# A change to a kernel

A Trainium2 kernel in raw Bass. Each change is traced through the code before it is run; then its result is given, and at the end why.

## The inputs

From the reference program:

~~~python
D_MODEL = 1024
BATCH = 1
SEQ = 256
DEPTH = 2
N_MIXERS = 2
ROPE_THETA = 500000.0
ROT_DIM = 16
Q_BLOCK = 128
NORM_EPS = 1e-6
NEG_INF = -1e30
DA_HEAD_DIM = 64
DA_V_DIM = 2 * DA_HEAD_DIM
DA_HEADS = D_MODEL // DA_V_DIM
NSA_HEAD_DIM = 64
NSA_HEADS = D_MODEL // NSA_HEAD_DIM
NSA_KV_GROUPS = 2
NSA_HEADS_PER_GROUP = NSA_HEADS // NSA_KV_GROUPS
NSA_CMP_BLOCK = 32
NSA_CMP_STRIDE = 16
NSA_CMP_HIDDEN = 4 * NSA_HEAD_DIM
NSA_SEL_BLOCK = 64
NSA_TOP_N = 16
NSA_WINDOW = 512
NSA_FORCE = 1e4
NSA_IN_DIM = NSA_HEADS * NSA_HEAD_DIM + 6 * NSA_KV_GROUPS * NSA_HEAD_DIM + 3 * NSA_HEADS
MOE_GROUPS = 4
MOE_EXPERTS_PER_GROUP = 8
MOE_EXPERTS = MOE_GROUPS * MOE_EXPERTS_PER_GROUP
MOE_TOP_K = 2
MOE_HIDDEN = D_MODEL // 4
GRID_W = 64
ROPE_THETA_2 = 10000.0
EPS = 1e-6
PLE_DIM = 256
MLA_HEADS = 8
MLA_Q_LORA = 256
MLA_KV_LORA = 128
MLA_NOPE = 64
MLA_ROPE = 32
MLA_V = 64
GLA_HEADS = 4
GLA_DK = 64
GLA_DV = 128
GLA_GATE_RANK = 16
GLA_GATE_NORM = 16.0
GLA_CHUNK = 64
def setup_inputs(seed=0):
    out = dict(first_inputs(seed))
    for name, value in second_inputs(seed + 1).items():
        if name != "x":
            out[name + "_2"] = value
    return out
def setup_inputs(seed=0):
    import zlib
    import numpy as np
    out = dict(_drawn_inputs(seed))
    spreads = {}
    factors = {'diff_lambda': 6.576,
     'diff_subln_g': 3.99,
     'nsa_cmp_pos': 8.0,
     'nsa_cmp_b1': 8.0,
     'moe_b_group': 8.0,
     'moe_b_expert': 6.658,
     'mla_q_norm_2': 8.0,
     'mla_kv_norm_2': 8.0,
     'gla_gate_w_fwd_2': 4.258,
     'gla_gate_b_fwd_2': 8.0,
     'gla_gate_w_bwd_2': 4.289,
     'gla_gate_b_bwd_2': 8.0,
     'gla_norm_2': 8.0,
     'gqa_q_norm_2': 8.0,
     'gqa_k_norm_2': 8.0,
     'ple_gate_b_2': 8.0}
    for name, (base, spread) in spreads.items():
        noise = np.random.default_rng([zlib.crc32(name.encode()), seed]).standard_normal(out[name].shape)
        drawn = base * np.exp(spread * noise) if base else spread * noise
        out[name] = __import__('jax').numpy.asarray(drawn.astype(out[name].dtype))
    for name, factor in factors.items():
        out[name] = (out[name] * factor).astype(out[name].dtype)
    return out
~~~

## The kernel

This version passes the check below. Parts that the changes do not touch are left out, as marked.

~~~python
import itertools
import math
from contextlib import ExitStack
import numpy as np
import concourse.bass as bass
from concourse import mybir
F32 = mybir.dt.float32
BF16 = mybir.dt.bfloat16
I32 = mybir.dt.int32
U32 = mybir.dt.uint32
ALU = mybir.AluOpType
ACT = mybir.ActivationFunctionType
AX = mybir.AxisListType.X
P = 128
T = 256
TT = T // P
# ... lines 17 to 28 left out
E1, TOPK, E1_FF = 32, 2, 256
BLK = 32
E1_BLOCKS = (TOPK * T + E1 * (BLK - 1)) // BLK + 1
E1_GROUPS = E1_BLOCKS // 4
E1_FIXED = (0, 8, 16, 24)
E1_LATER = E1_GROUPS - 1
E1_PLACES = 4 * E1_LATER
# ... lines 36 to 38 left out
PACKED = TOPK * T
assert E1_BLOCKS % 4 == 0 and RING == 12 and E1_FIXED[0] == 0 and PACKED == 4 * P
CONST = {}
def _layout():
    at = 0
    for name, n in (("ident", P), ("ones", P), ("mean", P), ("before", P), ("inv_freq", 1),
                    ("ones64", P), ("rot64", P), ("iota", P), ("slots", P), ("tri_f", P), ("tri_b", P),
                    ("slot_col", E1_GROUPS), ("spill", E1), ("first", E1), ("bump", E1), ("limits", T // BLK), ("step", 1),
                    ("chunk", 4), ("fold", 2 * NCMP), ("cmp_ok", TT * NCMP), ("cmp_bd", 2),
                    ("cos_m", T), ("sin_m", T), ("cos_g", T), ("sin_g", T),
                    ("eighth", 48), ("mod8", C)):
        CONST[name] = (at, n)
        at += n
    return at
# ... lines 53 to 62 left out
def shape_constants():
    c = np.zeros((P, N_CONST), np.float32)
    def put(name, a):
        at, n = CONST[name]
        c[:a.shape[0], at:at + n] = a
    def rotation(size, base, half, parts):
        r = np.zeros((P, P), np.float32)
        for b in range(base, parts, size):
            for i in range(half):
                r[b + half + i, b + i] = -1.0
                r[b + i, b + half + i] = 1.0
# ... lines 74 to 85 left out
    lane = BLK * E1_LATER * (i // BLK) + i % BLK
    fixed = BLK * (E1_AWAY + i // BLK) + i % BLK
    put("slots", np.broadcast_to(fixed.astype(np.float32), (P, P)))
    g = np.arange(E1_GROUPS)
    put("slot_col", np.where(g[None, :] == 0, fixed[:, None], lane[:, None] + BLK * (g[None, :] - 1)).astype(np.float32))
    own = np.array([E1_FIXED.index(e) if e in E1_FIXED else -1 for e in range(E1)])
    put("bump", np.broadcast_to(np.where(own < 0, BLK, 0).astype(np.float32), (P, E1)))
    put("first", np.broadcast_to(np.where(own < 0, -BLK, BLK * (E1_AWAY + own)).astype(np.float32), (P, E1)))
    put("spill", np.broadcast_to(np.where(own < 0, 0, -BLK - BLK * (E1_AWAY + own)).astype(np.float32), (P, E1)))
    limits = np.broadcast_to((BLK * np.arange(T // BLK)).astype(np.float32), (E1, T // BLK)).copy()
    limits[list(E1_FIXED), 0] = 2 * T
    put("limits", limits)
    put("chunk", np.broadcast_to((P * np.arange(4)).astype(np.float32), (P, 4)))
    second = np.append(np.where(own < 0, 0, BLK), 0).astype(np.float32)
# ... lines 100 to 125 left out
def program(nc, A, out):
    ctx = ExitStack()
    with ctx:
        sems = {}
        def S(name):
            if name not in sems:
                sems[name] = ctx.enter_context(nc.semaphore(name))
            return sems[name]
        def sb(name, shape, dt=F32):
            return ctx.enter_context(nc.sbuf_tensor(name, shape, dt))
        ps = ctx.enter_context(nc.psum_tensor("ps", [P, 8, 512], F32))
        ring = sb("ring", [P, RING, SLOT])
        cst = sb("cst", [P, N_CST])
        xT = sb("xT", [P, C, T])
        hT = sb("hT", [P, C, T])
        qT = sb("qT", [P, C, T])
        kT = sb("kT", [P, C, T])
        both = sb("both", [P, 2 * 2048 + BLK])
        vt = both[:, 0:2048]
        yT = both[:, 2048:4096].rearrange("p (c t) -> p c t", c=C)
        oT = sb("oT", [P, C, T])
        sqb = sb("sqb", [P, 1024])
        pb = sb("pb", [P, 2, 512])
        ptb = sb("ptb", [P, 2, 512])
        cosd = sb("cosd", [P, 2, T])
        identb = sb("identb", [P, P], BF16)
        trib = sb("trib", [P, P], BF16)
        colsA = sb("colsA", [P, 3, P])
        rows1b = sb("rows1", [P, 1100])
        rows1 = rows1b[0:1, :]
        wrb = sb("wr", [P, 2 * C * 52])
        gwb = sb("gw", [P, 2, T])
        extra = sb("extra", [P, 1536])
        cpad = extra[:, 1280:1536].rearrange("p (k n) -> p k n", k=C)
        mod = sb("mod", [P, 2, 48])
        modA = sb("modA", [P, 5, C])
        st = sb("st", [P, T])
        pn = sb("pn", [P, 512])
        rtmp = sb("rtmp", [P, 512])
        mx = sb("mx", [P, 2, 16])
        coef = sb("coef", [P, 8])
# ... lines 167 to 172 stand in the diff
        Dg, DAg = Dp[:, :, 0:P], Dp[:, :, P:2 * P]
        Cgb = pn[:, :].rearrange("p (b t) -> p b t", b=2)
        Cg = Cgb[:, 0, :]
        Lp = sb("Lp", [P, 2, TT, 4])
        i8 = sb("i8", [P, 2, TT, 8], U32)
        misc = sb("misc", [P, 64])
# ... lines 179 to 183 left out
        def K(name, parts=P):
            at, n = CONST[name]
            return cst[0:parts, at:at + n]
# ... lines 187 to 189 left out
        h_tokk = oT[:, :, :].rearrange("p c t -> p (c t)").rearrange("p (a k q) -> p a k q", a=TT, k=C)
        packed = both[:, 0:4096].rearrange("p (k s) -> p k s", k=C)
        packed_from = bass.AP(packed.tensor, packed.offset, [list(packed.ap[0]), [PACKED, C], [1, PACKED + BLK]])
        xblk = [hT[:, 4 * b:4 * b + 4, :].rearrange("p c t -> p (c t)").rearrange("p (k s) -> p k s", k=C) for b in range(2)]
# ... lines 194 to 204 left out
        const4 = CONST["slots"][0], CONST["slots"][0] + 512
        assert const4[1] + 512 <= CONST["cos_g"][0]
        guests = [[tiles(yT, 0, 4), tiles(yT, 4, 4)],
                  [tiles(cosd, 0, 2), wrb[:, 0:512], rows1b[:, 0:1024]],
                  [tiles(gwb, 0, 2), rtmp[:, :]] + [cst[:, at:at + 512] for at in const4],
# ... lines 210 to 223 left out
        posi = yT[:, 2, :].bitcast(I32)
# ... lines 225 to 238 left out
        R1, at = {}, 0
        for name, n in (("c", 8), ("final_g", 8), ("ln1_g_2", 16), ("ln1_b_2", 16), ("ln2_g_2", 16),
# ... lines 241 to 243 left out
            R1[name] = (at, n)
            at += n
# ... lines 246 to 278 left out
        def copy_to(*pairs, func=ACT.Copy):
# ... lines 280 to 317 left out
        def twice(dst):
            return [(lambda b, g=g: ps[64 * g:64 * g + 64, b, 0:T], dst[64 * half:64 * half + 64, g, :])
                    for g in range(2) for half in range(2)]
# ... lines 321 to 416 left out
        for tt in range(TT):
# ... lines 418 to 429 left out
        def ple_gate_jobs(layer, pairs):
            for s in pairs:
                def ev(bank, s=s):
                    for a in range(2):
                        c0 = T * (2 * s + a)
                        last = nc.scalar.activation(vt[:, c0:c0 + T], ps[:, bank, T * a:T * a + T], ACT.Sigmoid,
                                                    bias=col("ple_gate_b_2", 8 * layer + 2 * s + a))
# ... lines 437 to 515 left out
        def gathered_gain(m, k):
            if m < 2:
                return turned1[:, 0, k:k + 1], turned1[:, 1, k:k + 1]
            return turned2[:, 0, m - 2, k:k + 1], turned2[:, 1, m - 2, k:k + 1]
# ... lines 520 to 568 left out
        def pn_columns(i, c, tt):
            first = next(b for b in pn_batch if i in b)[0] if i < 8 else 8
            at = 0
            for x in range(first, i):
                at += pns[x][0][0].shape[-1] // T * TT * pns[x][1].shape[-1]
            w = pns[i][1].shape[-1]
            return slice(at + (TT * c + tt) * w, at + (TT * c + tt + 1) * w)
# ... lines 576 to 585 left out
        def step(kind, pairs, rows, first=True, last=True, out=None, scale=64 ** -0.5, coef=None, cmp=None):
            steps.append(dict(kind=kind, pairs=pairs, rows=rows, first=first, last=last, out=out, scale=scale,
# ... lines 588 to 597 left out
        for c in range(4):
            step("mla", [(qT[0:96, h, :], kT[0:96, h, :], [vm[:, tt, h, :] for tt in range(TT)])
                         for h in (2 * c, 2 * c + 1)], half_rows, out=oT[:, c, :], scale=96 ** -0.5)
# ... lines 601 to 612 left out
        for k, xs in st_span.items():
            for i, x in enumerate(xs):
# ... lines 615 to 620 left out
                if x["last"] and (at := i) in ADA_STEP.get(k, ()):
                    a = ADA_X[k] + ADA_STEP[k].index(at)
# ... lines 623 to 640 left out
        def stat(x, what):
            a = ("max", "bias", "sum", "coef").index(what)
            return mx[:, x["n"] % 2, 4 * a:4 * a + 4]
        at = [flat(qT)[:, 1024 * d:1024 * d + 1024].rearrange("p (a n) -> p a n", a=8) for d in range(2)]
# ... lines 645 to 658 left out
        rt_lg = rtv(0, 72, a=TT)
        rt_g8, rt_m8, rt_oh4 = rtv(72, 16, a=TT), rtv(88, 16, a=TT), rtv(104, 8, a=TT)
        rt_le, rt_L = rtv(112, 64, a=TT), rtv(304, 64, a=TT)
        rt_oh = rt[:, 176:304].rearrange("p (b a n) -> p b a n", b=2, a=TT)
        rt_c, rt_e, rt_t8 = rtv(432, 20), rtv(452, 8), rtv(460, 8, 32)
        rt_t8b = rtv(1072, 16)
# ... lines 665 to 679 stand in the diff
        def _(sp):
            for tt in range(TT):
                sp.dma_start(sq[:, 1024 * tt:1024 * tt + 1024], A["x"][0, P * tt:P * tt + P, :]).then_inc(S("x_in"), 16)
            def load(n, dst, src, wait=True):
                if n >= RING:
# ... lines 685 to 724 left out
            def load_experts1(m):
# ... lines 726 to 728 left out
                def fixed(s):
# ... lines 730 to 732 left out
                def block_at(g, j):
                    q = E1_LATER * j + g - 1
                    return (sp.value_load(ids[0:1, 0, q:q + 1], min_val=0, max_val=E1 - 1),
                            sp.value_load(ids[0:1, 1, q:q + 1], min_val=0, max_val=1))
# ... lines 737 to 740 left out
                for s in range(12):
                    fixed(s)
                sp.wait_ge(S("ids_ready"), m + 1)
                for g in range(1, E1_GROUPS):
                    at = [block_at(g, j) for j in range(4)]
                    for s in range(12):
                        routed(g, s, *at[s % 4])
            def load_experts2(l):
# ... lines 749 to 760 left out
                def load_guests(gs):
                    for g in gs:
                        at = 0
                        for piece in guests[g]:
                            n = piece.shape[-1]
                            sp.dma_start(piece, rows(0, GUESTS[g])[:, at:at + n]).then_inc(S(f"guest{guest_batch(g)}"), 16)
                            at += n
                        assert at == SLOT
# ... lines 769 to 794 left out
                for half in range(2):
                    for s in range(44, 48):
                        n, cols = e2_slot[l, E2_GROUPS - 1, s], slice(1024 * half, 1024 * half + 1024)
                        if half == 0:
                            sp.wait_ge(S("slot_used"), n - RING + 1)
                        sp.dma_start(ring[:, n % RING, cols], rows(E2_GROUPS - 1, s)[:, cols])\
                            .then_inc(S(f"slot{n % RING}" if half else "first_halves"), 16)
# ... lines 802 to 828 left out
        def _(pe):
# ... lines 830 to 869 left out
            def pn_sums(b):
                for i in pn_batch[b]:
# ... lines 872 to 874 left out
                    for c in range(n // T):
                        for tt in range(TT):
                            for a in range(len(srcs)):
                                at = n * a + T * c + P * tt
# ... lines 879 to 881 left out
            def pn_spread(i):
# ... lines 883 to 886 left out
                for c in range(n // T):
                    for tt in range(TT):
                        for h in range(w):
                            at, m = pn_columns(i, c, tt).start + h, P // w
# ... lines 891 to 943 left out
            def router_rows(m, bank, c0):
# ... lines 945 to 947 left out
                if m < 2:
                    mmul(ps[:, bank, c0:c0 + 36], K("ones", 1), rows1[0:1, RB0 + 36 * m:RB0 + 36 * m + 36],
                         start=False, stop=True)
                    for k in range(C):
                        r, at = 32 * (k // 2), 16 - 16 * (k % 2)
# ... lines 953 to 1106 left out
            def turn_heads(s):
# ... lines 1108 to 1110 left out
                for h, tt in itertools.product(range(2), range(TT)):
                    at = P * (2 * s + h)
                    last = tr(ps[:, 6 + s % 2, T * h + P * tt:T * h + P * tt + P], h_tok[:, tt, at:at + P])
# ... lines 1114 to 1119 left out
            def route1(m):
                ada_part(ADA_FIRST + ADA_ROUTER[m], ps[:, 0, 0:T])
                idle_products(1, 4)
                sel = rt_sel(E1)
# ... lines 1124 to 1127 left out
                rank_of(sel, E1, m).then_inc(S("rank_mm"), 1)
# ... lines 1129 to 1153 left out
            def gather():
                for k in range(C):
                    for tt in range(TT):
                        last = mmul(ps[:, 4 + k // 4, P * (k % 4):P * (k % 4) + P], h_tokk[:, tt, k, :],
                                    Dg[:, tt, :], start=(tt == 0), stop=(tt == 1))
                    if k % 4 == 3:
                        last.then_inc(S("xg_mm"), 1)
            def experts1(m):
                n0, ff, g0, x0 = slot_moe[m], E1_FF, E1_GROUPS * m, E1_HALVES * m
# ... lines 1163 to 1174 stand in the diff
                            last = mmul(ps[:, bank + k % 4 // 2, T * (k % 2):T * (k % 2) + T], h_tokk[:, tt, k, :],
# ... lines 1176 to 1192 stand in the diff
                                if k == C - 1:
                                    last.then_inc(S("slot_used"), 1)
                def scatter(g):
                    pe.wait_ge(S("e1_C"), g0 + g + 1)
                    for h in range(2):
# ... lines 1198 to 1209 left out
                def down(g):
                    pe.wait_ge(S("e1_hidT"), g0 + g + 1)
                    w = [slot_of(g, 8 + j) for j in range(4)]
                    for c in range(2):
                        for h in range(2):
                            for j in range(4):
                                last = mmul(ps[32 * j:32 * j + 32, 6 + h, :], hidT[:, c, 32 * j:32 * j + 32],
                                            w[j][:, D * c + 512 * h:D * c + 512 * h + 512],
                                            start=(c == 0), stop=(c == 1))
                                if c == 1 and h == 1:
# ... lines 1220 to 1227 stand in the diff
                        pe.wait_ge(S("Lw_ready"), m + 1)
                        for a in range(4):
                            for tt in range(TT):
                                o0 = T * (a % 2) + P * tt
# ... lines 1232 to 1249 stand in the diff
                l = m - 2
                def slot_of(i, s):
                    if i == 0 and s in GUESTS:
                        g = GUESTS.index(s)
                        gs = guest_batches[guest_batch(g)]
                        pe.wait_ge(S(f"guest{guest_batch(g)}"), 16 * sum(len(guests[x]) for x in gs) * (l + 1))
# ... lines 1256 to 1263 left out
                def spread_deviations():
                    for tt in range(TT):
                        for a, x in enumerate((rstd, away)):
                            last = mmul(ps[:, 7, T * a + P * tt:T * a + P * tt + P],
                                        x[:, tt:tt + 1].to_broadcast([P, P]), ident, start=True, stop=True)
# ... lines 1269 to 1287 left out
                def last_rows():
                    for which, name in enumerate(("ln2_g_2", "ln2_b_2")):
                        if which:
                            pe.wait_ge(S("tail_rows"), 1)
                        for c in range(C):
                            last = mmul(ps[:, 4 + c // 4, P * (c % 4):P * (c % 4) + P],
                                        col(name, C + c).to_broadcast([P, P]), ident, start=True, stop=True)
# ... lines 1295 to 1404 left out
            def gla_updates():
                await_need(pe, ("job", ev_gv[1]))
                pe.wait_ge(S("at_ready"), 2)
                for d in range(2):
                    for h in range(4):
                        c, half = h // 2, h % 2
# ... lines 1411 to 1553 left out
        def _(act):
            func = nc.scalar.activation
            chain = [0]
            def link(ins):
                chain[0] += 1
                ins.then_inc(S("act_chain"), 1)
                act.wait_ge(S("act_chain"), chain[0])
            def ada_row(x, bank):
                act.wait_ge(S("slot_used"), ada_slot(ADA_FIRST + x, 3) + 1)
                func(ada_rows[x], ps[:, bank, 0:T], ACT.Copy).then_inc(S("ada_evac"), 1)
# ... lines 1564 to 1573 left out
            def std(n):
                act.wait_ge(S("sq_mm"), plain(n) + 1)
                w = 64 if n else T
                func(st[:, 0:w], ps[:, 2, 0:w], ACT.Sqrt, bias=eps_col, scale=1.0 / D).then_inc(S("std_ready"), 1)
            def gain(n):
# ... lines 1579 to 1581 left out
                for c in range(GAIN_ACT):
                    if c % 2 == 0:
                        act.wait_ge(S("xn_ready"), 4 * scaled(n) + c // 2 + 1)
                    by, add = gain_of(n, c)
                    if add is None:
                        last = func(dst[:, c, :], dst[:, c, :], ACT.Copy, scale=by)
                    else:
                        last = func(dst[:, c, :], dst[:, c, :], ACT.Identity, scale=by, bias=add)
# ... lines 1590 to 1603 left out
            def pn_roots(b):
                act.wait_ge(S("pn_mm"), pn_batch[b][-1] + 1)
                for size in sorted({pns[i][2] for i in pn_batch[b]}):
# ... lines 1607 to 1609 left out
                    last = func(pn[:, cols], ps[:, 7, cols], ACT.Sqrt, bias=eps_col, scale=1.0 / size)
# ... lines 1611 to 1618 left out
            def exps(x):
# ... lines 1620 to 1623 left out
                for tt, cols in enumerate([slice(0, P), slice(P, P + T)] if x["causal"] else
                                          [slice(0, T), slice(T, 2 * T)]):
                    for u in range(2):
                        a = 2 * tt + u
                        last = func(p[:, u, cols], ps[:, b + u, cols], ACT.Exp, bias=stat(x, "bias")[:, a:a + 1],
                                    scale=x["scale"], accum_out=stat(x, "sum")[:, a:a + 1])
                last.then_inc(S("exp_done"), 1)
            def attention(name):
                xs = st_span[name]
                ada = ADA_STEP.get(name, ())
                def move(x):
# ... lines 1635 to 1638 left out
                    if x["kind"] == "diff":
                        last = func(pt[:, 0, 0:384], ps[:, 6 + n % 2, 0:384], ACT.Copy)
                    elif x["causal"]:
                        last = func(pt[:, :, 0:384], ps[:, 6:8, 0:384], ACT.Copy)
                    else:
                        last = func(pt, ps[:, 6:8, :], ACT.Copy)
# ... lines 1645 to 1649 left out
                for i, x in enumerate(xs):
                    if name == "nsa" or i >= 2:
                        exps(x)
                    if name == "nsa" and i == 0:
                        act.wait_ge(S("sc_sub"), 1)
                        for tt in range(TT):
                            last = func(PC[:, tt, :, 0:NCMP], PC[:, tt, :, 0:NCMP], ACT.Exp, scale=0.125)
# ... lines 1657 to 1659 left out
                    if name == "nsa" and i == 2:
                        act.wait_ge(S("pct_mm"), 1)
                        func(PcT.rearrange("p g t -> p (g t)"), ps[:, o_user["pc"] % 2, :], ACT.Copy)\
# ... lines 1663 to 1670 left out
                if name == "diff":
# ... lines 1672 to 1674 left out
                    func(pn[:, 0:16], pn[:, 0:16], ACT.Sqrt, bias=eps_col, scale=1.0 / P).then_inc(S("pn_std"), 1)
# ... lines 1676 to 1678 left out
            def tokens(m, tt):
# ... lines 1680 to 1682 left out
                rows = h_tokk[:, tt].rearrange("p k q -> p q k"), psf(tok_bank(tt), 2).rearrange("p (q k) -> p q k", k=C)
                if m < 2:
                    last = func(*rows, ACT.Copy, scale=rstd[:, tt:tt + 1])
                else:
                    last = func(*rows, ACT.Identity, scale=rstd[:, tt:tt + 1], bias=away[:, tt:tt + 1])
                if tt == 1:
                    last.then_inc(S("tok_ready"), 1)
            def root(m):
                func(misc[:, 54:55], eps_col, ACT.Sqrt)
                act.wait_ge(S("max_ready"), 2 * m + 1)
                func(rstd, mean_var[:, :, 1], ACT.Sqrt, bias=eps_col).then_inc(S("sum_ready"), 1)
                func(misc[:, 57:58], eps_col, ACT.Exp)
            def route1(m):
                root(m)
                act.wait_ge(S("max_ready"), 2 * m + 2)
                for tt in range(TT):
                    last = func(rt_e[:, 4 * tt:4 * tt + 4], rt_lg[:, tt, 0:4], ACT.Exp, bias=rt_c[:, tt:tt + 1],
# ... lines 1700 to 1706 left out
            def route2(m):
                root(m)
                act.wait_ge(S("max_ready"), 2 * m + 2)
                for tt in range(TT):
                    last = func(affL[:, 0, tt, 0:E2], rt_lg[:, tt, 0:E2], ACT.Exp, bias=rt_c[:, tt:tt + 1],
                                accum_out=rt_c[:, 2 + tt:3 + tt])
                last.then_inc(S("sum_ready"), 1)
                tokens(m, 0)
# ... lines 1715 to 1729 stand in the diff
                        last = func(packed[:, k, T * p:T * p + T], ps[:, bank + c // 2, T * (c % 2):T * (c % 2) + T],
                                    ACT.Identity, scale=by, bias=add)
                    last.then_inc(S("e1_xg_ready"), 1)
                def blocks(g):
                    for j in range(4):
                        q = E1_LATER * j + g - 1
# ... lines 1736 to 1752 stand in the diff
                    act.wait_ge(S("slot_used"), n0 + 12 * g + 12)
                    for h in range(2):
                        func(Yg[:, 512 * h:512 * h + 512], ps[:, 6 + h, :], ACT.Copy).then_inc(S(f"e1_Y{h}"), 1)
            def experts2(m):
                l = m - 2
                def gathered(n):
                    for h in range(2):
                        act.wait_ge(S("xg_mm"), 2 * n - 1 + h)
                        for c in range(4):
                            by, add = gathered_gain(m, 4 * h + c)
                            last = func(xg[:, 4 * h + c, :], ps[:, 4 + h, P * c:P * c + P], ACT.Identity,
                                        scale=by, bias=add)
                        last.then_inc(S("xg_ready"), 1)
                gathered(E2_GROUPS * l + 1)
                for i in range(E2_GROUPS):
                    n = E2_GROUPS * l + i + 1
                    act.wait_ge(S("C_mm"), n)
                    func(Cg[:, :], ps[:, 6, 0:T], ACT.Copy).then_inc(S("C_ready"), 1)
                    if i == 1:
                        act.wait_ge(S("p_mm"), l + 1)
                        func(tiles(hT, 2, 2), ps[:, 7, :], ACT.Copy).then_inc(S("pT_ready"), 1)
# ... lines 1774 to 1780 left out
                    if i + 1 < E2_GROUPS:
                        gathered(n + 1)
                    if final(l, i):
                        for which in range(2):
                            act.wait_ge(S("tail_mm"), which + 1)
                            func(tail_rows[which], psf(4, 2), ACT.Copy).then_inc(S("tail_rows"), 1)
                    act.wait_ge(S("slot_used"), e2_slot[l, i, 47] + 1)
                    for h in range(2):
                        func(Yg2[:, 512 * h:512 * h + 512], ps[:, 6 + h, :], ACT.Copy).then_inc(S(f"Y_ready{h}"), 1)
            def gla_gates():
# ... lines 1791 to 1793 left out
                func(lnb[0], lnb[0], ACT.Exp, scale=-1.0)
                link(func(lnb[1], lnb[1], ACT.Exp, scale=-1.0))
                for d in range(2):
                    func(lnb[d], lnb[d], ACT.Ln, bias=1.0).then_inc(S("ln_ready"), 1)
            def gla_decays():
                for d in range(2):
                    act.wait_ge(S("cum_mm"), d + 1)
                    func(gE[d][0], ps[:, 6 + d, :], ACT.Exp, scale=1.0 / 16.0)
                    func(gE[d][1], ps[:, 6 + d, :], ACT.Exp, scale=-1.0 / 16.0).then_inc(S("e_ready"), 1)
                for d in range(2):
                    act.wait_ge(S("diff_ready"), d + 1)
                    func(gE[d][2], gE[d][2], ACT.Exp, scale=1.0 / 16.0).then_inc(S("el_ready"), 1)
# ... lines 1806 to 1821 left out
            for name in ("gqa_q_norm_2", "gqa_k_norm_2"):
                a, _ = R1[name]
                for half in range(2):
                    param(rowsA[a:a + 1, 1, 64 * half:64 * half + 64], A[name])
            param(rowsA[0:32, 2, :], A["nsa_cmp_pos"].rearrange("l a (j e) d -> (l a j) (e d)", e=2))
            act.dma_start(posi, A["positions"].to_broadcast([P, T])).then_inc(S("others"), 16)
# ... lines 1828 to 1831 left out
            for a in range(4):
                func(pair_dst(xT, a), ps[:, a, :], ACT.Copy).then_inc(S("x_turned"), 1)
            squares(0)
            act.wait_ge(S("cols_mm"), 1)
            func(colsA[:, :, :].rearrange("p a n -> p (a n)"), ps[:, 4, 0:384], ACT.Copy).then_inc(S("cols_ready"), 1)
# ... lines 1837 to 1843 left out
            func(ada_rows01, ps[:, 0, :], ACT.Copy).then_inc(S("ada_evac"), 1)
# ... lines 1845 to 1854 left out
            for s in range(4):
                act.wait_ge(S("pn_mm"), s + 1)
                func(pair_dst(qT, s), ps[:, 6 + s % 2, :], ACT.Copy, scale=coef[:, 2:3]).then_inc(S("pn_sq"), 1)
# ... lines 1858 to 1863 left out
            for m in range(2):
                func(gh[:, m, :], ps[:, 6, 32 * m:32 * m + 30], ACT.Gelu_apprx_tanh, bias=col("nsa_cmp_b1", m))
            for m in range(2):
                for g in range(2):
                    src = ps[:, 6, 64 + 32 * m + NCMP * g:64 + 32 * m + NCMP * g + NCMP]
                    last = func(gh8[:, m, g, :, 0:NCMP],
                                src.rearrange("p (o n) -> p o n", o=1).to_broadcast([P, 8, NCMP]),
                                ACT.Gelu_apprx_tanh, bias=col("nsa_cmp_b1", 2 + m))
# ... lines 1872 to 1874 left out
            func(vt[:, 0:512], ps[:, 7, :], ACT.Copy).then_inc(S("vt_ready"), 1)
            act.wait_ge(S("vt_mm"), 2)
            func(sc_rows.rearrange("p g t -> p (g t)"), ps[:, 6, :], ACT.Copy).then_inc(S("vt_ready"), 1)
# ... lines 1878 to 1921 left out
            func(rstd, mean_var[:, :, 1], ACT.Sqrt, bias=eps_col).then_inc(S("std_ready"), 1)
        @block.vector
        def _(dve):
            V = nc.vector
            chain = [0]
            def link(ins):
                chain[0] += 1
                ins.then_inc(S("dve_chain"), 1)
                dve.wait_ge(S("dve_chain"), chain[0])
# ... lines 1931 to 1939 left out
            def scale(n):
# ... lines 1941 to 1943 left out
                if n:
                    V.reciprocal(st[:, 0:64], st[:, 0:64]).then_inc(S("spread_in"), 1)
                    dve.wait_ge(S("spread_mm"), 1 + plain(n))
                    by = ps[:, 3, 0:T]
                else:
                    link(V.reciprocal(st[:, :], st[:, :]))
                    by = st[:, :]
# ... lines 1951 to 1991 left out
            def router_weights(m, bank=4, c0=128):
# ... lines 1993 to 1996 left out
                by = modA[:, 2 * m + 1, :] if m < 2 else colsA[:, 1, R1["ln1_g_2"][0] + 8 * (m - 2):][:, 0:C]
# ... lines 1998 to 2004 left out
            def gain(n):
                dst = hT if n < 4 else xT
                dve.wait_ge(S("xn_ready"), 4 * scaled(n) + 4)
                for c in range(GAIN_ACT, C):
                    by, add = gain_of(n, c)
# ... lines 2010 to 2061 left out
            def neg_max(x):
                n, b, m = x["n"], 2 + 2 * (x["n"] % 2), stat(x, "max")
                dve.wait_ge(S("s_done"), n + 1)
                if x["causal"]:
                    V.tensor_reduce(m[:, 0:2], ps[:, b:b + 2, 0:P], AX, ALU.max)
                    link(V.tensor_reduce(m[:, 2:4], ps[:, b:b + 2, P:P + T], AX, ALU.max))
                else:
                    link(V.tensor_reduce(m.rearrange("p (t u) -> p u t", t=TT),
                                         ps[:, b:b + 2, :].rearrange("p u (t n) -> p u t n", t=TT), AX, ALU.max))
                V.tensor_scalar(stat(x, "bias"), m, -x["scale"], None, ALU.mult).then_inc(S("nm_ready"), 1)
            def normalise(x):
# ... lines 2073 to 2083 left out
                else:
# ... lines 2085 to 2087 left out
                    for tt, cols in enumerate((slice(0, P), slice(P, P + T)) if x["causal"] else
                                              (slice(0, T), slice(T, 2 * T))):
                        w = cols.stop - cols.start
                        rb = r[:, 2 * tt:2 * tt + 2].rearrange("p (u o) -> p u o", o=1).to_broadcast([P, 2, w])
# ... lines 2092 to 2138 left out
            def route1(m):
                for_sel = rt_sel(E1)
# ... lines 2141 to 2152 left out
                link(V.tensor_tensor(rt_oh4, iota[:, 0:4].rearrange("p (o n) -> p o n", o=1).to_broadcast([P, TT, 4]),
                                     rt_c[:, 8:10].rearrange("p (a o) -> p a o", o=1).to_broadcast([P, TT, 4]),
                                     ALU.is_equal))
                msk = rt_oh4.rearrange("p a (g o) -> p a g o", o=1).to_broadcast([P, TT, 4, 8])
                lm = rt_le.rearrange("p a (g e) -> p a g e", g=4)
# ... lines 2158 to 2160 left out
                for tt in range(TT):
                    last = V.max(rt_m8[:, tt, :], rt_le[:, tt, :])
                link(last)
                for tt in range(TT):
                    last = V.max_index(i8[:, 1, tt, :], rt_m8[:, tt, :], rt_le[:, tt, :])
                V.tensor_tensor(rt_c[:, 4:6], rt_m8[:, :, 1], rt_m8[:, :, 0], ALU.subtract).then_inc(S("v10_ready"), 1)
                link(last)
                link(V.tensor_copy(rt_c[:, 10:14].rearrange("p (a t) -> p t a", a=2), i8[:, 1, :, 0:2]))
                link(V.tensor_tensor(rt_oh.rearrange("p b a n -> p (b a) n"),
                                     iota[:, 0:E1].rearrange("p (o n) -> p o n", o=1).to_broadcast([P, 4, E1]),
                                     rt_c[:, 10:14].rearrange("p (a o) -> p a o", o=1).to_broadcast([P, 4, E1]),
                                     ALU.is_equal))
                V.tensor_tensor(for_sel, rt_oh[:, 0, :, :], rt_oh[:, 1, :, :], ALU.add).then_inc(S("sel_ready"), 1)
# ... lines 2174 to 2176 left out
                link(V.tensor_reduce(rt_nblk, rt_t8, AX, ALU.add))
                V.tensor_scalar(rt_countB, K("ones")[0:32, :], rt_c[0:32, 16:17], None, ALU.mult)
                V.tensor_scalar(rt_nblkB, K("ones")[0:32, :], rt_nblk, None, ALU.mult).then_inc(S("blocks_ready"), 1)
                link(V.scalar_tensor_tensor(rt_shift, rt_nblk, -float(BLK), rt_c[0:32, 16:17], ALU.mult, ALU.add))
                link(V.tensor_tensor(rt_shift, rt_shift, K("step", 32), ALU.add))
                dve.wait_ge(S("rank_mm"), m + 1)
                V.tensor_copy(rt_le, ps[:, 5, 0:128].rearrange("p (a n) -> p a n", a=TT)[:, :, 0:E1])
                link(V.tensor_tensor(rt_rank, ps[:, 5, 0:128].rearrange("p (a n) -> p a n", a=TT)[:, :, 0:E1],
                                     K("bump").rearrange("p (o n) -> p o n", o=1).to_broadcast([P, TT, E1]), ALU.add))
                link(V.tensor_tensor(rt_at, rt_rank, K("first").rearrange("p (o n) -> p o n", o=1)
                                     .to_broadcast([P, TT, E1]), ALU.add))
                dve.wait_ge(S("blocks_mm"), 3 * m + 2)
                link(V.tensor_copy(rt_base, ps[:, 4, 64:131]))
                link(V.tensor_tensor(rt_end, rt_base[0:32, 34:35], rt_nblk, ALU.add))
# ... lines 2191 to 2196 stand in the diff
                link(V.tensor_tensor(rt_at, rt_at, rt_rank, ALU.add))
                for a in range(2):
# ... lines 2199 to 2205 stand in the diff
                link(V.tensor_tensor(rt_new[:, 1:E1_PLACES], rt_count[:, 1:E1_PLACES], rt_count[:, 0:E1_PLACES - 1],
                                     ALU.not_equal))
                link(V.memset(rt_new[:, 0:E1_PLACES:E1_LATER], 1.0))
                V.scalar_tensor_tensor(ids[0:1, 1, :], iota[0:1, 0:E1_PLACES], rt_base[0:1, 32:33], rt_new,
                                       ALU.is_lt, ALU.mult)
                link(V.scalar_tensor_tensor(rt_count, iota[0:1, 0:E1_PLACES], float(BLK), ps[0:1, 4, 400:400 + E1_PLACES],
# ... lines 2212 to 2227 stand in the diff
                link(V.tensor_tensor(rt_c[:, 14:16], rt_c[:, 14:16], rt_c[:, 2:4], ALU.mult))
                link(V.reciprocal(Lw[:, 2, :], rt_c[:, 14:16]))
                V.tensor_tensor(Lw[:, 3, :], Lw[:, 2, :], rt_c[:, 6:8], ALU.mult).then_inc(S("Lw_ready"), 1)
                if m == 0:
                    ada_vectors(1, 1, 1, ps[:, 5, 0:T], 3)
# ... lines 2233 to 2235 left out
            def route2(m):
                deviation(m)
                logits(m)
                link(V.tensor_reduce(rt_c[:, 4:6], rt_lg[:, :, 0:E2], AX, ALU.max))
# ... lines 2240 to 2255 left out
                dve.wait_ge(S("rank_mm"), m + 1)
                rk = ps[:, 5, 0:128].rearrange("p (a n) -> p a n", a=TT)[:, :, 0:E2]
                link(V.scalar_tensor_tensor(affL[:, 1, :, 0:E2], rk, 1.0, sel, ALU.add, ALU.mult))
            def dispatch1(half):
                for tt, c in itertools.product(range(TT), range(2)):
                    d, n = Dk[half][:, tt, P * c:P * c + P], 2 * half + c
# ... lines 2262 to 2282 stand in the diff
                    if (m, g) in LATE_ROUTER:
                        router_weights(LATE_ROUTER[m, g], 1, 256)
                    V.tensor_tensor(hid[:, 0:ff], sg[:, 0:ff], ps[:, 1, 0:ff], ALU.mult).then_inc(S("e1_hid"), 1)
                    dve.wait_ge(S("e1_hT_mm"), g0 + g + 1)
                    V.tensor_copy(hidT[:, 0:2, :].rearrange("p c s -> p (c s)"), ps[:, 6, 0:ff])\
                        .then_inc(S("e1_hidT"), 1)
                    if g == 0:
                        dve.wait_ge(S("lr_ready"), m + 1)
# ... lines 2291 to 2302 left out
            def dispatch2(l, e):
                def blocks(x):
                    return x.rearrange("p (j s) -> p j s", j=4)
                def column(a, tt):
                    return affL[:, a, tt, e:e + 4].rearrange("p (j o) -> p j o", o=1).to_broadcast([P, 4, 32])
                io = iota[:, 1:33].rearrange("p (o s) -> p o s", o=1).to_broadcast([P, 4, 32])
                for tt in range(TT):
                    last = V.tensor_tensor(blocks(Dg[:, tt, :]), io, column(1, tt), ALU.is_equal)
# ... lines 2311 to 2354 left out
            def last_norm():
# ... lines 2356 to 2365 left out
                for tt in range(TT):
                    for h in range(2):
                        cols = slice(512 * h, 512 * h + 512)
                        last = V.scalar_tensor_tensor(h_tok[:, tt, cols], ps[:, 2 * tt + h, :], mean_var[:, tt, 0:1],
                                                      tail_rows[0][:, cols], ALU.subtract, ALU.mult)
# ... lines 2371 to 2378 left out
            def gla_stage():
                for d in range(2):
                    dve.wait_ge(S("ln_ready"), d + 1)
                    V.scalar_tensor_tensor(la[d].rearrange("p a n -> p (a n)"), psf(4 + d), 0.0, lnb[d],
                                           ALU.min, ALU.subtract).then_inc(S("la_ready"), 1)
                for d in range(2):
# ... lines 2385 to 2388 left out
                    lb = gdec[d][:, 0, :].rearrange("p (n o) -> p n o", o=1).to_broadcast([P, 8, 64])
                    V.tensor_copy(gdec[d][:, 1, :], gE[d][0].rearrange("p (n l) -> p n l", l=64)[:, :, last_tok])
                    V.tensor_tensor(gE[d][2].rearrange("p (n l) -> p n l", l=64), lb, cum, ALU.subtract)\
# ... lines 2392 to 2399 left out
                for d in range(2):
                    dve.wait_ge(S("at_mm"), d + 1)
                    V.tensor_copy(kdt[d].rearrange("p a n -> p (a n)"), ps[:, 2 + d, :])
                    tri = K("tri_f" if d == 0 else "tri_b").rearrange("p (o n) -> p o n", o=1).to_broadcast([P, 8, P])
                    V.tensor_tensor(at[d], psf(4 + 2 * d, 2).rearrange("p (a n) -> p a n", a=8), tri, ALU.mult)\
# ... lines 2405 to 2453 left out
            V.tensor_scalar(trib[:, :], K("before"), -NEG, None, ALU.mult)
# ... lines 2455 to 2458 left out
            V.tensor_reduce(misc[0:1, 2:4], pr, AX, ALU.add).then_inc(S("lam_part"), 1)
# ... lines 2460 to 2540 left out
            def mask_compressed():
# ... lines 2542 to 2547 left out
                V.tensor_tensor(PCf, PCf, rt[:, 440:472].rearrange("p (h o) -> p h o", o=1).to_broadcast([P, 32, NCMP]),
                                ALU.subtract).then_inc(S("sc_sub"), 1)
            def weigh_compressed():
# ... lines 2551 to 2560 left out
                V.tensor_tensor(PCf, PCf, rt[:, 480:512].rearrange("p (h o) -> p h o", o=1)
                                .to_broadcast([P, 32, NCMP]), ALU.mult).then_inc(S("pc_ready"), 1)
# ... lines 2563 to 2631 left out
~~~

## The check

Each version is built for the chip and then run in the instruction-level simulator with its race detector on. The run must end, and the outputs must be finite and agree with the reference within bounds. A version can fail by a data race, a semaphore race, a deadlock, NaN or inf, wrong values, a read of memory that it has not written, or a refusal by the build. The simulator fills memory that was never written with NaN and refuses most reads of bytes that still belong to an earlier tile.

## Change 1, to the kernel above

~~~diff
--- before.py
+++ after.py
@@ -167,6 +167,7 @@
         gates = sb("gates", [P, TT, 48])
         rt = sb("rt", [P, 1100])
         ids = sb("ids", [1, 3, E1_PLACES], I32)
+        fixed_at = sb("fixed_at", [1, 4], I32)
         Lw = sb("Lw", [P, 4, TT])
         affL = sb("affL", [P, 2, TT, E2 + 4])
         Dp = sb("Dp", [P, TT, 2 * P])
@@ -665,15 +666,16 @@
         rt_nblk, rt_nblkB, rt_base, rt_cmp = rtv(468, 1, 32), rtv(470, P, 32), rtv(600, 67), rtv(916, E1_PLACES, 32)
         rt_done, rt_end, rt_shift, rt_countB = rtv(304, E1_PLACES, 32), rtv(350, 1, 32), rtv(352, 1, 32), rtv(690, P, 32)
         rt_pos = rtv(1048, 4)
+        rt_pr = rt_le
         rt_ohat = rt[:, 690:818].rearrange("p (b a n) -> p b a n", b=2, a=TT)
         rt_rank, rt_over, rt_at = rtv(820, 64, a=TT), rtv(884, 32), rtv(980, 64, a=TT)
         rt_selT, rt_m8e = rtv(700, T, E2), rtv(960, 8, E2)
         rt_new, rt_count = rtv(700, E1_PLACES, 1), rtv(750, E1_PLACES, 1)
         def rt_sel(n):
             return rtv(368, TT * n, a=TT)
-        D0 = st[:, :].rearrange("p (a n) -> p a n", a=TT)
-        E1_HALVES = 6
-        E1_DISPATCHES = 3
+        E1_HALVES = 4
+        E1_DISPATCHES = 2
+        E1_MOVES = E1_LATER + 2
         LATE_ROUTER = {(0, 2): 2, (0, 4): 3}
         block = ctx.enter_context(nc.Block())
         @block.sync
@@ -1163,12 +1165,6 @@
                 def slot_of(g, s):
                     slot_in(n0 + 12 * g + s)
                     return ring[:, (n0 + 12 * g + s) % RING, :]
-                def gather_first(half, bank):
-                    for k in range(4 * half, 4 * half + 4):
-                        for tt in range(TT):
-                            last = mmul(ps[:, bank, P * (k % 4):P * (k % 4) + P], h_tokk[:, tt, k, :],
-                                        D0[:, tt, :], start=(tt == 0), stop=(tt == 1))
-                    last.then_inc(S("e1_xg_mm"), 1)
                 def gather_half(p, half, bank):
                     for k in range(4 * half, 4 * half + 4):
                         for tt in range(TT):
@@ -1176,17 +1172,14 @@
                                         Dk[p][:, tt, :], start=(tt == 0), stop=(tt == 1))
                     last.then_inc(S("e1_xg_mm"), 1)
                 def gate_up(g):
-                    if g:
-                        pe.wait_ge(S("e1_xs"), E1_LATER * m + g)
-                    else:
-                        pe.wait_ge(S("e1_xg_ready"), x0 + 1)
+                    pe.wait_ge(S("e1_xs"), E1_MOVES * m + (g + 2 if g else 1))
                     for a in range(2):
                         if a == 1 and (m, g) in LATE_ROUTER:
                             router_rows(LATE_ROUTER[m, g], 1, 256)
                         w = [slot_of(g, 4 * a + j) for j in range(4)]
                         for k in range(C):
                             if g == 0 and a == 0 and k == 4:
-                                pe.wait_ge(S("e1_xg_ready"), x0 + 2)
+                                pe.wait_ge(S("e1_xs"), E1_MOVES * m + 2)
                             for j in range(4):
                                 last = mmul(ps[32 * j:32 * j + 32, a, 0:ff], xblk[g % 2][:, k, 32 * j:32 * j + 32],
                                             w[j][:, ff * k:ff * k + ff], start=(k == 0), stop=(k == C - 1))
@@ -1220,8 +1213,12 @@
                                     last.then_inc(S("slot_used"), 1)
                 pe.wait_ge(S("tok_ready"), m + 1)
                 pe.wait_ge(S("e1_D"), E1_DISPATCHES * m + 1)
-                gather_first(0, 0)
-                gather_first(1, 6)
+                gather_half(0, 0, 0)
+                pe.wait_ge(S("e1_D"), E1_DISPATCHES * m + 2)
+                gather_half(1, 0, 2)
+                gather_half(0, 1, 6)
+                pe.wait_ge(S("e1_xg_ready"), x0 + 2)
+                gather_half(1, 1, 2)
                 for g in range(E1_GROUPS):
                     gate_up(g)
                     if g == 0:
@@ -1232,18 +1229,9 @@
                                 last = mmul(ps[:, 2 + a // 2, o0:o0 + P], Lw[:, a, tt:tt + 1].to_broadcast([P, P]), ident,
                                             start=True, stop=True)
                         last.then_inc(S("lr_mm"), 1)
-                        pe.wait_ge(S("e1_D"), E1_DISPATCHES * m + 2)
-                        gather_half(0, 0, 4)
                     if g:
                         scatter(g - 1)
                     hidden_T(g)
-                    if g == 0:
-                        gather_half(0, 1, 0)
-                        pe.wait_ge(S("e1_D"), E1_DISPATCHES * m + 3)
-                        pe.wait_ge(S("lr_ready"), m + 1)
-                        gather_half(1, 0, 2)
-                        pe.wait_ge(S("e1_xg_ready"), x0 + 3)
-                        gather_half(1, 1, 4)
                     down(g)
                 scatter(E1_GROUPS - 1)
             def experts2(m):
@@ -1715,15 +1703,8 @@
                 tokens(m, 1)
             def experts1(m):
                 n0, ff, x0 = slot_moe[m], E1_FF, E1_HALVES * m
-                def gathered_first(half, bank):
-                    act.wait_ge(S("e1_xg_mm"), x0 + half + 1)
-                    for c in range(4):
-                        by, add = gathered_gain(m, 4 * half + c)
-                        last = func(xblk[0][:, 4 * half + c, :], ps[:, bank, P * c:P * c + P],
-                                    ACT.Identity, scale=by, bias=add)
-                    last.then_inc(S("e1_xg_ready"), 1)
                 def gathered(p, half, bank):
-                    act.wait_ge(S("e1_xg_mm"), x0 + 2 * p + half + 3)
+                    act.wait_ge(S("e1_xg_mm"), x0 + 2 * half + p + 1)
                     for c in range(4):
                         k = 4 * half + c
                         by, add = gathered_gain(m, k)
@@ -1736,17 +1717,24 @@
                         at = act.value_load(ids[0:1, 2, q:q + 1], min_val=0, max_val=PACKED)
                         last = func(xblk[g % 2][:, :, 32 * j:32 * j + 32], packed_from[:, :, bass.ds(at, BLK)], ACT.Copy)
                     last.then_inc(S("e1_xs"), 1)
-                gathered_first(0, 0)
-                gathered_first(1, 6)
+                for half in range(2):
+                    if half:
+                        act.wait_ge(S("e1_xs"), E1_MOVES * m + 1)
+                    gathered(0, half, (0, 6)[half])
+                    gathered(1, half, 2)
+                    act.wait_ge(S("e1_xg_ready"), x0 + 2 * half + 2)
+                    act.wait_ge(S("fixed_ready"), m + 1)
+                    for j in range(4):
+                        at = act.value_load(fixed_at[0:1, j:j + 1], min_val=0, max_val=PACKED)
+                        last = func(xblk[0][:, 4 * half:4 * half + 4, 32 * j:32 * j + 32],
+                                    packed_from[:, 4 * half:4 * half + 4, bass.ds(at, BLK)], ACT.Copy)
+                    last.then_inc(S("e1_xs"), 1)
                 for g in range(E1_GROUPS):
                     act.wait_ge(S("slot_used"), n0 + 12 * g + 4)
                     func(sg[:, 0:ff], ps[:, 0, 0:ff], ACT.Silu).then_inc(S("e1_sg"), 1)
                     if g == 0:
                         act.wait_ge(S("lr_mm"), m + 1)
                         func(sqb[:, :], psf(2, 2), ACT.Copy).then_inc(S("lr_ready"), 1)
-                        for p, half, bank in ((0, 0, 4), (0, 1, 0), (1, 0, 2), (1, 1, 4)):
-                            gathered(p, half, bank)
-                        act.wait_ge(S("e1_xg_ready"), x0 + E1_HALVES)
                         act.wait_ge(S("ids_ready"), m + 1)
                     if g + 1 < E1_GROUPS:
                         blocks(g + 1)
@@ -2191,6 +2179,19 @@
                 V.tensor_scalar(rt_done, iota[0:32, 0:E1_PLACES], rt_end, None, ALU.is_ge)
                 V.tensor_scalar(rt_cmp, iota[0:32, 0:E1_PLACES], rt_base[0:32, 34:35], None, ALU.is_ge)\
                     .then_inc(S("blocks_ready"), 1)
+                link(V.tensor_tensor(rt_pr, rt_le,
+                                     rt_base[:, 35:67].rearrange("p (o n) -> p o n", o=1).to_broadcast([P, TT, E1]), ALU.add))
+                for a in range(2):
+                    last = V.tensor_tensor(rt_ohat[:, a, :, :], rt_oh[:, a, :, :], rt_pr, ALU.mult)
+                link(last)
+                link(V.tensor_reduce(rt_pos.rearrange("p (b a) -> p b a", b=2), rt_ohat, AX, ALU.add))
+                link(V.tensor_tensor(Lp[:, :, :, :].rearrange("p b a n -> p (b a) n"),
+                                     rt_pos.rearrange("p (b o) -> p b o", o=1).to_broadcast([P, 2 * TT, 4]),
+                                     K("chunk").rearrange("p (o n) -> p o n", o=1).to_broadcast([P, 2 * TT, 4]),
+                                     ALU.subtract))
+                V.tensor_copy(fixed_at[0:1, :], rt_base[0:1, 35:67:8]).then_inc(S("fixed_ready"), 1)
+                dispatch1(0)
+                dispatch1(1)
                 link(V.scalar_tensor_tensor(rt_over, rt_base[:, 0:E1], float(BLK), K("spill"), ALU.mult, ALU.add))
                 over = rt_over.rearrange("p (o n) -> p o n", o=1).to_broadcast([P, TT, E1])
                 link(V.scalar_tensor_tensor(rt_rank, rt_rank, float(BLK), over, ALU.is_ge, ALU.mult))
@@ -2199,7 +2200,6 @@
                     last = V.tensor_tensor(rt_ohat[:, a, :, :], rt_oh[:, a, :, :], rt_at, ALU.mult)
                 link(last)
                 link(V.tensor_reduce(Lw[:, 0:2, :], rt_ohat, AX, ALU.add))
-                dispatch_first()
                 dve.wait_ge(S("blocks_mm"), 3 * m + 3)
                 V.tensor_scalar(ids[0:1, 0, :], ps[0:1, 4, 256:256 + E1_PLACES], -1.0, None, ALU.add)
                 link(V.tensor_copy(rt_count, ps[0:1, 4, 256:256 + E1_PLACES]))
@@ -2212,16 +2212,6 @@
                                             ALU.mult, ALU.add))
                 V.tensor_scalar(ids[0:1, 2, :], rt_count, float(BLK), float(PACKED), ALU.add, ALU.min)\
                     .then_inc(S("ids_ready"), 1)
-                link(V.tensor_tensor(rt_rank, rt_le,
-                                     rt_base[:, 35:67].rearrange("p (o n) -> p o n", o=1).to_broadcast([P, TT, E1]), ALU.add))
-                for a in range(2):
-                    last = V.tensor_tensor(rt_oh[:, a, :, :], rt_oh[:, a, :, :], rt_rank, ALU.mult)
-                link(last)
-                link(V.tensor_reduce(rt_pos.rearrange("p (b a) -> p b a", b=2), rt_oh, AX, ALU.add))
-                link(V.tensor_tensor(Lp[:, :, :, :].rearrange("p b a n -> p (b a) n"),
-                                     rt_pos.rearrange("p (b o) -> p b o", o=1).to_broadcast([P, 2 * TT, 4]),
-                                     K("chunk").rearrange("p (o n) -> p o n", o=1).to_broadcast([P, 2 * TT, 4]),
-                                     ALU.subtract))
                 dve.wait_ge(S("sum_ready"), 2 * m + 2)
                 dve.wait_ge(S("e1_ready"), m + 1)
                 link(V.tensor_scalar(rt_c[:, 14:16], rt_c[:, 6:8], 1.0, None, ALU.add))
@@ -2262,21 +2252,12 @@
                     link(V.tensor_scalar(d, iota, Lp[:, 0, tt, n:n + 1], None, ALU.is_equal))
                     last = V.scalar_tensor_tensor(d, iota, Lp[:, 1, tt, n:n + 1], d, ALU.is_equal, ALU.add)
                 last.then_inc(S("e1_D"), 1)
-            def dispatch_first():
-                fixed = K("slots")
-                for tt in range(TT):
-                    link(V.tensor_scalar(D0[:, tt, :], fixed, Lw[:, 0, tt:tt + 1], None, ALU.is_equal))
-                    last = V.scalar_tensor_tensor(D0[:, tt, :], fixed, Lw[:, 1, tt:tt + 1], D0[:, tt, :],
-                                                  ALU.is_equal, ALU.add)
-                last.then_inc(S("e1_D"), 1)
             def combine1(g):
                 at = K("slot_col")[:, g:g + 1]
                 link(V.scalar_tensor_tensor(rtmp[:, :], rows_of[:, 0, :], at, rows_of[:, 1, :], ALU.is_equal, ALU.mult))
                 V.tensor_tensor(Cgb[:, g % 2, :], rtmp[:, 0:T], rtmp[:, T:2 * T], ALU.add).then_inc(S("e1_C"), 1)
             def experts1(m):
                 n0, ff, g0, x0 = slot_moe[m], E1_FF, E1_GROUPS * m, E1_HALVES * m
-                dispatch1(0)
-                dispatch1(1)
                 for g in range(E1_GROUPS):
                     dve.wait_ge(S("e1_sg"), g0 + g + 1)
                     dve.wait_ge(S("slot_used"), n0 + 12 * g + 8)
~~~

### Trace

1. The hunks, in order.
 - Adds `fixed_at`, [1,4] I32 in SBUF.
 - Names `rt_pr = rt_le`, drops `D0` (in `st`), sets `E1_HALVES` 6→4 and `E1_DISPATCHES` 3→2, adds `E1_MOVES = E1_LATER + 2`.
 - PE: `gather_first` is removed, and `gate_up` waits on `e1_xs` in place of `e1_xg_ready`.
 - PE: four `gather_half` calls move ahead of group 0, on banks 0-1, 2-3, 6-7, 2-3. The gathers inside group 0 go, with their `e1_D`, `lr_ready` and `e1_xg_ready` waits.
 - ACT: `gathered_first` is removed, the `gathered` wait is renumbered, and group 0's `xblk[0]` is copied from `packed` at offsets in `fixed_at`.
 - DVE: packed positions, `Lp`, `fixed_at` and both `dispatch1` calls move before the overflow arithmetic. `dispatch_first` and the later position code go.

2. Constants. `E1_BLOCKS` = (512 + 992)//32 + 1 = 48, so there are 12 groups, `E1_LATER` = 11, `E1_PLACES` = 44 and `E1_MOVES` = 13. ACT raises `e1_xs` once per half (2), then once per `blocks(g)` for g = 1..11, which makes 13 per layer. Group 0 waits 13m+1 and, at k = 4, 13m+2. Group 1 waits 13m+3, group 6 waits 13m+8, group 11 waits 13m+13. Each value is the matching copy's increment.

3. Gather counts. PE raises `e1_xg_mm` in the order (p,half) = (0,0), (1,0), (0,1), (1,1). ACT waits `x0 + 2 * half + p + 1`, giving 1, 2, 3, 4 at m = 0 and 5..8 at m = 1. Banks on ACT are 0, 2, 6, 2, equal to PE's. `e1_xg_ready` rises four times per layer. `e1_D` rises twice, and PE waits 2m+1 before `Dk[0]` and 2m+2 before `Dk[1]`.

4. Is a PSUM bank overwritten before it is read?
 - The fourth gather reuses banks 2-3 and waits `e1_xg_ready` x0+2, which is ACT's read of the second gather.
 - `gate_up(0)` writes bank 0 after `e1_xs` 13m+1, raised after `gathered(0, 0, 0)` read banks 0-1.
 - The `Lw` products write banks 2-3 after all of `gate_up(0)`, whose k = 4 wait needs 13m+2. ACT raises that only after `x0 + 2 * half + 2` = x0+4.
 - `hidden_T` and `down` on 6-7 come after the same wait.

5. The removed `pe.wait_ge(S("lr_ready"), m + 1)`: can a later PE write hit banks 2-3 while ACT copies them into `sqb`? After the products, PE runs `hidden_T(0)` and `down(0)` on 6-7, then `gate_up(1)` on 0-1. `scatter(0)`, whose banks are left out, first waits `e1_C` g0+1. DVE waits `lr_ready` m+1 at g == 0 before that group's combining. So the order survives through `e1_C`.

6. Banks 2, 3 and 7 are now written earlier than before. `tok_ready` m+1 covers the token reads. The routing reads printed are banks 4 and 5, which the gathers leave alone. The definition of `tok_bank` is left out, and nothing printed shows another reader at that time.

7. DVE arithmetic. `rt_le` is the copy of the ranks from bank 5; several linked instructions follow it before the new in-place add. Does anything need the raw ranks later? The only later reader was the removed `rt_rank` sum, and `rt_rank` and `rt_at` hold their own sums already. The products go to `rt_ohat` rather than into `rt_oh`, so `rt_oh` is intact for the later product with `rt_at`. The reduction into `rt_pos` (1048-1051) is linked before `rt_ohat` is rewritten, and 1048 is clear of `rt_at` (980-1043).

8. `rt_ohat` (690-817) overlaps `rt_countB` (690-817), a PE operand. Is it overwritten before PE has read it? `rt_base[:, 35:67]` is the prefix of counts and arrives with the second product, waited as `blocks_mm` 3m+2 before the new write. The matmul lines are left out. The later `rt_ohat` write already stood before the 3m+3 wait, so no printed read of `rt_countB` lies between the old and new place.

9. `fixed_at`. `rt_base[0:1, 35:67:8]` takes columns 35, 43, 51, 59: four values, for experts 0, 8, 16 and 24, equal to `E1_FIXED`. The write is VectorE, SBUF to SBUF, with a cast. ACT waits `fixed_ready` m+1 before each set of loads. At m = 1 the rewrite is behind DVE's waits on `e1_sg` of layer 0, which ACT issues after its loads. 16 bytes are added; the total cannot be formed.

10. Values. Position = prefix + rank, so rows at..at+31 are ranks 0..31 of the fixed expert, then rows of following experts. Slot numbers for the fixed experts start at `BLK * (E1_AWAY + own)`, and `slot_col` for g = 0 is the same `fixed` list. A surplus row is claimed by no token's slot, so its weight in `Cgb` is 0. That row only has to be finite.

11. Bounds and stale bytes. The largest start is 512; k = 7 ends at 7·512 + 544 = 4128, the width of `both`. In half 0, k = 3 with a start above 480 runs into columns 2048-2079, k = 4 of `packed`, which half 1 has not filled. Is it then overwritten while being read? Half 1 begins with `act.wait_ge(S("e1_xs"), E1_MOVES * m + 1)`, the completion of that read. The bytes are `yT[:, 0, 0:32]` at m = 0, an earlier work buffer. The lines that last write `yT` before m = 0 are left out; the surplus row is unused if finite.

12. ACT reading its own output: `act.wait_ge(S("e1_xg_ready"), x0 + 2 * half + 2)` stands between the `packed` writes and the copies. At m = 1, `packed` is rewritten after `e1_xg_mm`, which PE raises after `gate_up(11)` waited 13, the last `blocks` read.

13. Deadlock. `dispatch1` is now before the `blocks_mm` 3m+3 wait and needs only `Lp`, linked before it. PE's third block product needs `blocks_ready`, raised earlier on DVE. ACT needs `fixed_ready` before the moves and `ids_ready` only before `blocks(1)`. DVE reaches `ids_ready` without anything from experts1 on ACT. PE then waits `Lw_ready` after `gate_up(0)`, and `Lw_ready` needs `sum_ready`, which ACT raised in `route1`. No cycle.

14. Storage of `Dk` is left out. It is now written before `Lw_ready` work instead of after. The printed work between (ids, `Lw`) names no such buffer. The old readers ran after the `sqb` copy and the new ones before it, which shortens its life at that end. DVE still defines `x0`.

15. Weighing. Counts, banks and arithmetic close. The riskiest new access is half 0's copy running past k = 3 into the unfilled k = 4; its overwrite is closed by the `e1_xs` wait at half 1, and its values carry weight zero. What remains open is the left-out placement of `Dk` and earlier users of `both`. The forecast is a pass.

Verdict before the run: it passes the check (chance of passing: 80 in 100).

### Result

The version passed the check. It also gave the right result on a Trainium2 chip.

## Why change 1 passed

A near version failed with a data race:

~~~text
PsumBankConflict: PSUM bank conflict (core 0): PE WRITE(ps) and the earlier Activation READ(ps) both use PSUM bank 0, partitions 0-31, and nothing orders them: the earlier instruction is Activation instruction #143 and engine PE is only synchronized with Activation instructions through #141.
Prior Instruction I-13170 : ACT Activation out=[dt.float32@both_set+2560:[[4128, 128], [1, 256]]] in=[dt.float32@ps_set+256:[[4096, 128], [1, 256]], dt.float32@rows1_set+1037:[[1100, 128], [1, 1]], dt.float32@rows1_set+1029:[[1100, 128], [1, 1]], 0] func=ActivationFunctionType.Identity 
[cut]
~~~

From that version to this one:

~~~diff
--- before.py
+++ after.py
@@ -674,5 +674,4 @@
         def rt_sel(n):
             return rtv(368, TT * n, a=TT)
-        D0 = st[:, :].rearrange("p (a n) -> p a n", a=TT)
         E1_HALVES = 4
         E1_DISPATCHES = 2
@@ -1215,10 +1214,10 @@
                 pe.wait_ge(S("tok_ready"), m + 1)
                 pe.wait_ge(S("e1_D"), E1_DISPATCHES * m + 1)
-                gather_half(0, 0, 6)
+                gather_half(0, 0, 0)
                 pe.wait_ge(S("e1_D"), E1_DISPATCHES * m + 2)
                 gather_half(1, 0, 2)
-                gather_half(0, 1, 0)
-                pe.wait_ge(S("e1_xg_ready"), x0 + 1)
-                gather_half(1, 1, 6)
+                gather_half(0, 1, 6)
+                pe.wait_ge(S("e1_xg_ready"), x0 + 2)
+                gather_half(1, 1, 2)
                 for g in range(E1_GROUPS):
                     gate_up(g)
@@ -1720,6 +1719,8 @@
                     last.then_inc(S("e1_xs"), 1)
                 for half in range(2):
-                    gathered(0, half, (6, 0)[half])
-                    gathered(1, half, (2, 6)[half])
+                    if half:
+                        act.wait_ge(S("e1_xs"), E1_MOVES * m + 1)
+                    gathered(0, half, (0, 6)[half])
+                    gathered(1, half, 2)
                     act.wait_ge(S("e1_xg_ready"), x0 + 2 * half + 2)
                     act.wait_ge(S("fixed_ready"), m + 1)
~~~

The easiest place to break is the PSUM banks around `gate_up(0)`. It writes bank 0 after `e1_xs` reaches 13m+1, when ACT has moved only half 0. Its k = 4 wait for 13m+2 comes too late for bank 0's first products. So nothing of half 1 may be read from bank 0.

Here `gather_half(0, 0, 0)` puts the p = 0 part of half 0 in banks 0-1, and ACT reads it before raising 13m+1. Half 1 uses 6-7 and 2-3, which PE rewrites only after the 13m+2 wait.

The near version had `gather_half(0, 1, 0)` and `(6, 0)[half]`. The message's `both_set+2560` is 5·512, so k = 5, and `ps_set+256` is bank 0, c = 1: half 1, p = 0. The PE write named is likely `gate_up(0)`'s first products in bank 0, since 13m+1 covers only the earlier half-0 ACT work.

The rule comes from the message and the PSUM page: PE and ACT accesses to one bank and quadrant must be ordered.

The near version also lacked `act.wait_ge(S("e1_xs"), E1_MOVES * m + 1)`, which keeps half 1's packing off the columns that half 0's copy may still read past k = 3. Its cut message shows only the bank conflict; what that omission alone does is not run.

The trace in hindsight. The forecast was right. Step 4 decided it: it tied bank 0 to 13m+1 and banks 2-3 and 6-7 to 13m+2. The near version broke the first of these ties. Step 11 closed the second difference, the `e1_xs` wait.

Step 14 is false in "The old readers ran after the `sqb` copy": the old `gather_half(0, 0, 4)` followed `lr_mm` and `e1_D` only. The removed `lr_ready` wait stood just before `gather_half(1, 0, 2)`. Step 6's list of banks written earlier is incomplete: `gather_half(0, 0, 0)` also writes bank 1, which the old `gather_first(0, 0)` did not touch and `gate_up(0)` wrote first.

Steps 5, 6, 8, 11 and 14 rested partly on left-out lines: the place of `combine1`, `tok_bank`, the block products, earlier users of `yT`, and storage of `Dk`. The pass settles these for the checker only on the inputs that it ran, and the chip gave the right result.

To carry over. When gathers are reassigned to PSUM banks and consumed in halves, check for each bank that a wait before its next PE write covers the last ACT read of that bank, not just the read of the first half. Where a copy runs past its half, check that the next half's writes wait for it.
